# A change to a kernel

A Trainium2 kernel in raw Bass. Each change is traced through the code before it is run; then its result is given, and at the end why.

## The inputs

From the reference program:

~~~python
D_MODEL = 1024
BATCH = 1
SEQ = 512
DEPTH = 2
CTX_LEN = 256
GRID_W = 64
N_MOD = 9
ATTN_WIDTH = 512
CONV_WIDTH = 256
FOURIER_WIDTH = 256
MIX_WIDTH = ATTN_WIDTH + CONV_WIDTH + FOURIER_WIDTH
N_HEADS = 4
HEAD_DIM = 64
V_DIM = 2 * HEAD_DIM
QK_WIDTH = N_HEADS * 2 * HEAD_DIM
V_WIDTH = N_HEADS * V_DIM
ATTN_IN = 2 * QK_WIDTH + V_WIDTH
CONV_IN = 2 * CONV_WIDTH
IN_WIDTH = ATTN_IN + CONV_IN + FOURIER_WIDTH
CONV_K = 31
FOURIER_GROUPS = 4
FOURIER_GDIM = FOURIER_WIDTH // FOURIER_GROUPS
D_FF = 2816
ROPE_BASE = 10000.0
ROT_AXIS = HEAD_DIM // 2
Q_BLOCK = 128
EPS = 1e-6
kernel_name = "hybrid_diffattn_conformer_fnet_macaron_dit"
~~~

The reference program's inputs, by name, type and shape:

~~~text
x: float32 [1, 512, 1024]
c: float32 [1, 1024]
ctx: float32 [1, 256, 1024]
c_ctx: float32 [1024]
w_ada: float32 [2, 1024, 9216]
b_ada: float32 [2, 9216]
g_ffn1: float32 [2, 1024]
g_mix: float32 [2, 1024]
g_ffn2: float32 [2, 1024]
w_ffn1_gate: float32 [2, 1024, 2816]
w_ffn1_up: float32 [2, 1024, 2816]
w_ffn1_down: float32 [2, 2816, 1024]
w_ffn2_gate: float32 [2, 1024, 2816]
w_ffn2_up: float32 [2, 1024, 2816]
w_ffn2_down: float32 [2, 2816, 1024]
w_in: float32 [2, 1024, 2304]
lambda_q1: float32 [2, 64]
lambda_k1: float32 [2, 64]
lambda_q2: float32 [2, 64]
lambda_k2: float32 [2, 64]
g_subln: float32 [2, 128]
w_dw: float32 [2, 31, 256]
b_dw: float32 [2, 256]
g_conv_ln: float32 [2, 256]
b_conv_ln: float32 [2, 256]
w_pw: float32 [2, 256, 256]
b_pw: float32 [2, 256]
w_fourier: float32 [2, 256, 256]
b_fourier: float32 [2, 256]
w_out: float32 [2, 1024, 1024]
g_final: float32 [1024]
~~~

## The kernel

This version passes the check below. Parts that the changes do not touch are left out, as marked.

~~~python
import math
from contextlib import ExitStack
import numpy as np
import concourse.bass as bass
from concourse import mybir
DEPTH = 2
D = 1024
LAT, CTX = 512, 256
TOK = LAT + CTX
KD = D // 128
FF = 2816
GW = 256
NG = FF // GW
HEADS = 4
# ... lines 15 to 20 left out
EPS = 1e-6
GRID_W = 64
RING = 3
# ... lines 24 to 62 left out
def units_of(l):
    return [(h, s, t) for h in range(HEADS) for s in range(len(mix_segs(l))) for t in range(mix_segs(l)[s][1] // 128)]
def score_slots(l):
    out, n, busy_until = [], 0, [0, 0, 0]
    for i, (h, s, t) in enumerate(units_of(l)):
        mine = [(n + k) % 3 for k in range(2 if s == 0 else 1)]
        n += len(mine)
        out.append((mine, max(busy_until[x] for x in mine)))
        for k, x in enumerate(mine):
            busy_until[x] = 2 * i + (k + 1 if s == 0 else 2)
    return out
# ... lines 74 to 80 stand in the diff
    n = len(units_of(l))
    return range(attention_steps(l)[-1] - OT_LAG + 1, n)
def units_before(l):
    return sum(len(units_of(x)) for x in range(l))
def segs_before(l):
    return sum(len(mix_segs(x)) for x in range(l))
def last_unit(l, h, s):
    return max(i for i, u in enumerate(units_of(l)) if u[:2] == (h, s))
OUT_ORDER = (2, 3, 0, 1)
class Plan:
# ... lines 91 to 102 left out
    def slot(self, key, bank=None):
        if bank is None:
            bank = self.bank
            self.bank = (bank + 1) % 8
        self.slots[key] = (self.n, bank, self.uses[bank])
        self.n += 1
        self.uses[bank] += 1
# ... lines 110 to 141 left out
        after = (1, 3, 4, 6)[f]
# ... lines 143 to 180 left out
    def mix(self, l):
        ms = mix_segs(l)
        ns = len(ms)
        nt = sum(n for _, n in ms) // 128
# ... lines 185 to 234 left out
        u = units_of(l)
        self.before_att.append(list(self.uses))
        for i in attention_steps(l):
            if 0 <= i - OT_LAG < len(u):
                self.slot(("OT", l, i - OT_LAG), 6)
            if i < len(u):
                self.slots[("score", l, i)] = (self.n, None, None)
                self.n += 1
            if 0 <= i - T_LAG < len(u):
                self.slot(("T", l, i - T_LAG, 0), 6)
            if 0 <= i - O_LAG < len(u):
                self.slot(("O", l, i - O_LAG), 7)
# ... lines 247 to 253 stand in the diff
        for v, s in out_order(l):
            for c in range(2):
                self.slot(("out", l, 2 * v + c, s))
                if (v, c, s) == (2, 0, seg_order(3 * l + 2)[1]):
                    self.slot(("stat", 3 * l + 2, seg_order(3 * l + 2)[0]))
            self.used(("out", l, v), ("out", l, 2 * v + 1, s))
        self.slot(("stat", 3 * l + 2, seg_order(3 * l + 2)[1]))
# ... lines 261 to 277 left out
def trunk(nc, a):
    F, R = mybir.dt.float32, mybir.dt.float32r
# ... lines 280 to 282 left out
    with ctx:
        used = [0]
        used[0] = (nc.sbuf_base + 31) // 32 * 32
        def at(name, shape, dt, offset):
            return nc.alloc_sbuf_tensor_at(name, shape, dt, offset=offset, align_bytes=4)
# ... lines 288 to 293 left out
        h_hi = sb("h_hi", [128, KD, TOK], R)
# ... lines 295 to 302 left out
        ident = sb("ident", [128, 128])
# ... lines 304 to 312 left out
        gsub = sb("gsub", [128, DEPTH])
        epsc = sb("epsc", [128, 1])
        neglam = sb("neglam", [128, DEPTH])
# ... lines 316 to 318 left out
        rs = sb("rs", [128, 2, 2])
        M = (used[0] + 31) // 32 * 32
        S3 = 4 * TOK
# ... lines 322 to 331 left out
        side_raw = [at(f"side_raw{i}", [128, 2, 512], F, M + 14 * S3 + 4096 * i) for i in range(2)]
        side_acc = at("side_acc", [128, 2, 512], F, M + 14 * S3 + 8192)
        side_col = at("side_col", [128, 8, 32], F, M + 12 * S3)
        ada_places = [h_at, h_at + 4 * TILE, h_at + 8 * TILE, h_lo_at, h_lo_at + 4 * TILE, h_lo_at + 8 * TILE,
                      w_hi_at + 8 * TILE, w_lo_at + 8 * TILE, M + 14 * S3]
        ada_homes = [(b, half) for b in BEFORE for half in range(2)] + [(5, 1)]
        ada_buf = {key: at(f"ada_buf{i}", [128, TILE], F, ada_places[i]) for i, key in enumerate(ada_homes)}
        sel = at("sel", [128, 2], F, M + 9 * S3 + 1024)
        lamw = at("lamw", [128, 4], F, sums_at)
        xnat = at("xnat", [128, TOK // 128, D], F, M)
        vstage = at("vstage", [128, 3, 128], F, M + 10 * S3)
        tapstage = at("tapstage", [128, 128], F, M + 9 * S3 + 1024 + 64)
        lamv = at("lamv", [128, DEPTH, 4, HD], F, M + 10 * S3 + 2048)
        lamp = at("lamp", [128, HD], F, M + 10 * S3 + 2048 + 2048)
        part = at("part", [128, 2, 512], F, M + 14 * S3 + 8192)
        kT = at("kT", [128, HEADS, TOK], F, M)
        qT = at("qT", [128, HEADS, TOK], F, M + 4 * S3)
        vN = at("vN", [128, TOK // 128, QKW], F, M + 8 * S3)
        xN = at("xN", [128, TOK // 128, CONVW], F, M + 12 * S3)
        yline = at("yline", [128, 2, LINE], F, M + 14 * S3)
        acc_at = M + 14 * S3 + 4 * 2 * LINE
        acc = at("acc", [128, 2, LINE - 2 * HALF], F, (acc_at + 31) // 32 * 32)
        e0 = at("e0", [128, 3, TOK], F, M + 12 * S3)
        zT = at("zT", [128, 2, 2, TOK], F, h_lo_at)
        fT = at("fT", [128, 2, TOK], F, M + 12 * S3)
        krope = at("krope", [128, LAT], F, M + 12 * S3)
        csq = at("csq", [128, 2, TOK], F, h_at + 4 * S3)
# ... lines 359 to 375 stand in the diff
        ps = ctx.enter_context(nc.psum_tensor("ps", [128, 8, 512], F))
        pflat = ps[:].rearrange("p b n -> p (b n)")
        def sem(name):
            return ctx.enter_context(nc.semaphore(name))
        products = sem("products")
        bank_free = [sem(f"bank_free{b}") for b in range(8)]
        raw_landed = [sem(f"raw_landed{i}") for i in range(RING)]
# ... lines 383 to 417 left out
        osq_done = sem("osq_done")
        o_scaled = sem("o_scaled")
        head_hi_done = sem("head_hi_done")
        max_done = sem("max_done")
        exp_done = sem("exp_done")
# ... lines 423 to 429 left out
        def lin(value, key, g, it):
# ... lines 431 to 433 left out
            step = value(key(g + 2)) - v
# ... lines 435 to 439 left out
        def wait_products(eng, key, g=None, it=None):
            eng.wait_ge(products, number(key) if g is None else lin(number, key, g, it))
        def wait_bank(pe, key, g=None, it=None):
            k0 = key if g is None else key(g)
            use = plan.slots[k0][2]
            if use or it is not None:
                pe.wait_ge(bank_free[plan.slots[k0][1]], use if g is None else lin(lambda k: plan.slots[k][2], key, g, it))
        def wait_freed(eng, key, g=None, it=None):
            k0 = key if g is None else key(g)
            eng.wait_ge(bank_free[plan.slots[k0][1]], freed(key) if g is None else lin(freed, key, g, it))
        def bank_of(key):
            return plan.slots[key][1]
        def pt(key, n=512):
            return ps[:, plan.slots[key][1], 0:n]
# ... lines 454 to 480 left out
        def load_sizes(key):
            dst = raw_of(key)
            k = key[0]
            if k == "ada":
                _, l, b, half = key
# ... lines 486 to 518 left out
        def _(sp):
# ... lines 520 to 522 left out
            sp.dma_start(ident[:], a["ident"]).then_inc(ident_landed, 16)
# ... lines 524 to 562 left out
            def in_loop(f, k, g, it):
                key = (k, f, g)
                old, later = plan.tiles[plan.raw[key] - RING], plan.tiles[plan.raw[(k, f, g + 2)] - RING]
                was, step = plan.split[old] + 1, plan.split[later] - plan.split[old]
                sp.wait_ge(w_split, it * step + was)
# ... lines 568 to 589 left out
            while i < len(order):
# ... lines 591 to 610 left out
                if key[0] == "U" and key[2] == 0:
                    f = key[1]
                    if f == 1:
                        wait_products(sp, ("OT", 0, len(units_of(0)) - 1))
# ... lines 615 to 629 left out
        def _(pool):
            nc.gpsimd.memset(ones[:], 1.0).then_inc(pool_const, 1)
            nc.gpsimd.memset(epsc[:], EPS).then_inc(pool_const, 1)
            def split(key):
# ... lines 634 to 636 left out
                nc.gpsimd.tensor_tensor(w_lo[n % RING][:], raw_of(key)[:], w_hi[n % RING][:].bitcast(F), ALU.subtract)\
                    .then_inc(w_split, 1)
            made = [0]
            def step(ins):
                ins.then_inc(pool_step, 1)
                made[0] += 1
            def settle():
# ... lines 644 to 693 stand in the diff
                for s, j in square_order(q):
                    if q % 3 == 2 and (s, j) == (seg_order(q)[1], 6):
                        for key in POOL_SPLITS[q]:
                            split(key)
                    if j == 0:
                        continue
                    o, n = PIECES[s][:2]
# ... lines 701 to 703 left out
                    nc.gpsimd.tensor_tensor(sqsum[:, o:o + n], sqsum[:, o:o + n], sq[:, j % 2, o:o + n], ALU.add)\
# ... lines 705 to 715 left out
        def _(pe):
# ... lines 717 to 720 left out
            def stat(q, s):
# ... lines 722 to 724 left out
                mm(pt(("stat", q, s), n), ones[:], sqsum[:, o:o + n], start=True, stop=True).then_inc(products, 1)
            def ada(blocks):
                pe.wait_ge(cpad_ready, 4)
                for n, b in enumerate(blocks):
# ... lines 729 to 750 left out
                    last.then_inc(products, 1)
# ... lines 752 to 754 left out
            def turn(b):
# ... lines 756 to 762 left out
                last.then_inc(products, 1)
            def ffn(f):
                q = NORM_OF[f]
                ss = segs_of(q)
                def gate_up(g, it=None):
                    for c in range(2):
                        for w in "gu":
# ... lines 770 to 772 left out
                            for s, (o, n) in enumerate(ss):
# ... lines 774 to 778 left out
                                last.then_inc(products, 1)
                def gate_up_first():
                    wait_split(("G", f, 0))
                    first, second = seg_order(q)
                    for s in (first, second):
                        o, n = PIECES[s][:2]
                        for ws, cs_ in (("g", (0, 1)), ("u", (0, 1))) if s == first else (("gu", (0,)), ("gu", (1,))):
# ... lines 786 to 790 left out
                            for k in range(KD):
# ... lines 792 to 794 left out
                                for c in cs_:
                                    for w in ws:
# ... lines 797 to 800 left out
                                        if k == KD - 1:
                                            last.then_inc(products, 1)
                        if f == 0 and s == 1:
                            ada(BETWEEN)
                def down(g, it=None):
# ... lines 806 to 809 left out
                    for j, s in down_order(len(ss)):
# ... lines 811 to 816 left out
                        last.then_inc(products, 1)
                        if (j, s) == (SIDE_AT, len(ss) - 1):
                            side(g + 1, it)
                def side(g, it=None):
# ... lines 821 to 830 left out
                    last.then_inc(products, 1)
# ... lines 832 to 846 left out
                for s in (first, second):
                    o, n = PIECES[s][:2]
                    for j in range(KD):
# ... lines 850 to 854 left out
                        last.then_inc(products, 1)
# ... lines 856 to 859 left out
            def columns(key, outs, q):
                wait_split(key)
                wh, wl = wk(key, KD)
                for slot, col, (o, n) in outs:
# ... lines 864 to 867 left out
                    last.then_inc(products, 1)
            def rows(key, slots):
                wait_split(key)
                wh, wl = wk(key, KD)
                for t, slot in slots:
                    wait_bank(pe, slot)
                    for k in range(KD):
                        last = mm3(pt(slot, 256), h_hi[:, k, 128 * t:128 * t + 128], h_lo[:, k, 128 * t:128 * t + 128],
                                   wh[:, k, :], wl[:, k, :], k == 0, k == KD - 1)
                    last.then_inc(products, 1)
            def keys_first(l):
# ... lines 879 to 881 left out
                for s, heads in ((1, range(HEADS)), (0, (0, 1)), (0, (2, 3))):
# ... lines 883 to 885 left out
                    for k in range(KD):
# ... lines 887 to 890 left out
                        for h in heads:
                            wh, wl = wk(("K", l, h // 2), KD)
                            col = 128 * (h % 2)
                            last = mm3(pt(("K", l, h, s), n), wh[:, k, col:col + 128], wl[:, k, col:col + 128],
                                       h_hi[:, k, o:o + n], h_lo[:, k, o:o + n], k == 0, k == KD - 1)
                            if k == KD - 1:
                                last.then_inc(products, 1)
# ... lines 898 to 904 stand in the diff
                q = 3 * l + 1
                keys_first(l)
                for c in range(2):
                    columns(("conv", l, c), [(("conv" + w, l, c, s), 128 if w == "g" else 0, ms[s])
                                             for w in "ga" for s in range(ns)], q)
                for v in range(2):
                    columns(("Q", l, v), [(("Q", l, 2 * v + c, s), 128 * c, ms[s]) for c in range(2) for s in range(ns)], q)
                for v in range(2):
                    rows(("V", l, v), [(t, ("V", l, v, t)) for t in range(TOK // 128)])
                rows(("four", l), [(t, ("X", l, t)) for t in range(sum(n for _, n in ms) // 128)])
# ... lines 915 to 917 left out
                for v, s in out_order(l):
# ... lines 919 to 923 left out
                    for slots in ((outs,) if v == 0 else ((x,) for x in outs)):
                        for slot, _ in slots:
                            wait_bank(pe, slot)
                        for i, k in enumerate(order):
                            if v == 0 and k >= 6:
                                wait_freed(pe, ("Fo", l, k - 6, s))
# ... lines 930 to 937 stand in the diff
                            for slot, col in slots:
                                last = mm3(pt(slot, n), wh[:, k, col:col + 128], wl[:, k, col:col + 128],
                                           h_hi[:, k, o:o + n], x_lo[:, k, o:o + n], i == 0, i == KD - 1)
                                if i == KD - 1:
                                    last.then_inc(products, 1)
                        if slots[0][0] == ("out", l, 4, seg_order(q + 1)[1]):
                            stat(q + 1, seg_order(q + 1)[0])
            def fourier(l):
                ms = mix_segs(l)
                ns = len(ms)
                nt = sum(n for _, n in ms) // 128
                before = 2 * segs_before(l)
                small = raw_of(("W", l))[:].rearrange("p (i k n) -> p i k n", i=4, k=2)
                def conv_mean():
                    pe.wait_ge(acc_ready, 2 * (l + 1))
                    for s, (o, n) in enumerate(ms):
                        ao = 0 if s == 0 else C_CTX - HALF
                        wait_bank(pe, ("mean", l, s))
                        for c in range(2):
                            last = mm(pt(("mean", l, s), n), ones[:], acc[:, c, ao:ao + n], start=(c == 0), stop=(c == 1))
                        last.then_inc(products, 1)
                def conv_var():
                    pe.wait_ge(csq_done, before + 2 * ns)
                    wait_bank(pe, ("var", l))
                    for t in range(nt):
                        for c in range(2):
                            last = mm(ps[:, bank_of(("var", l)), t:t + 1], csq[:, c, 128 * t:128 * t + 128], ones[:, 0:1],
                                      start=(c == 0), stop=(c == 1), skip_group_check=True)
                    last.then_inc(products, 1)
                def conv_spread():
                    pe.wait_ge(diag_ready, sum(n for x in range(l) for _, n in mix_segs(x)) // 128 + nt)
                    for s, (o, n) in enumerate(ms):
# ... lines 970 to 973 left out
                        last.then_inc(products, 1)
                def point_wise():
                    for p in range(2):
                        for s, (o, n) in enumerate(ms):
# ... lines 978 to 983 left out
                            last.then_inc(products, 1)
# ... lines 985 to 989 left out
                wait_freed(pe, ("X", l, nt - 1))
                wait_freed(pe, ("X", l, nt - 2))
                for j in range(2):
                    for w in "CS":
                        big = raw_of((w, l))[:].rearrange("p (k n) -> p k n", k=4)
                        for s, (o, n) in enumerate(ms):
# ... lines 996 to 1002 left out
                            last.then_inc(products, 1)
# ... lines 1004 to 1006 left out
                for j in range(2):
                    for s, (o, n) in enumerate(ms):
# ... lines 1009 to 1013 left out
                        last.then_inc(products, 1)
                for p in range(2):
                    for s, (o, n) in enumerate(ms):
# ... lines 1017 to 1022 left out
                        last.then_inc(products, 1)
                point_wise()
            def attention(l):
# ... lines 1026 to 1030 left out
                for b in range(6):
                    pe.wait_ge(bank_free[b], plan.before_att[l][b])
                for i in attention_steps(l):
                    if 0 <= i - OT_LAG < len(us):
                        turn_o(l, i - OT_LAG)
                    if i < len(us):
                        h, s, t = us[i]
                        if t == 0 and s == 0:
                            pe.wait_ge(q_ready, HEADS * l + h + 1)
                            pe.wait_ge(k_ready, HEADS * l + h + 1)
                            wait_freed(pe, ("K", l, h, 1))
                        mine, need = slots[i]
                        if need:
                            pe.wait_ge(exp_done, e_before + need)
# ... lines 1045 to 1053 left out
                        last.then_inc(products, 1)
                    def turn_p(half):
# ... lines 1056 to 1062 left out
                        last.then_inc(products, 1)
                    if 0 <= i - T_LAG < len(us):
                        turn_p(0)
                    if 0 <= i - O_LAG < len(us):
# ... lines 1067 to 1074 left out
                        last.then_inc(products, 1)
                    if 0 <= i - T_LAG < len(us) and us[i - T_LAG][1] == 0:
                        turn_p(1)
                pe.wait_ge(exp_done, e_before + 2 * len(us))
            def turn_vector(i):
                wait_bank(pe, ("vec", i))
                n, src = VECTORS[i]
                nc.tensor.transpose(ps[:, bank_of(("vec", i)), 0:n], src[0:n], ident[0:n, 0:n]).then_inc(products, 1)
            pe.wait_ge(ident_landed, 16)
            for s in (1, 0):
                o, n = BOTH[s]
                pe.wait_ge(ctx_landed if s else x_landed, 16 * (n // 128))
                for j in range(KD):
# ... lines 1088 to 1092 left out
                    last.then_inc(products, 1)
# ... lines 1094 to 1102 left out
            for i, t in enumerate(OUT_ORDER):
                pe.wait_ge(y_done, KD * (i // 2 + 1))
                for half in range(2):
# ... lines 1106 to 1110 left out
                    last.then_inc(products, 1)
        act_fn = nc.scalar.activation
# ... lines 1113 to 1119 left out
        def _(act):
            steps = [0]
            def split(key, g=None, it=None):
# ... lines 1123 to 1125 left out
                if s >= RING:
# ... lines 1127 to 1129 left out
                    else:
                        step = number(plan.lastuse[split_keys[plan.split[key(g + 2)] - RING]]) - number(old)
                        act.wait_ge(products, number(old) if it is None else it * step + number(old))
                act_fn(w_hi[s % RING][:], raw_of(k0)[:], ACT.Copy).then_inc(w_hi_done, 1)
# ... lines 1134 to 1140 left out
            def root(q, s):
# ... lines 1142 to 1144 left out
                act_fn(std[:, o:o + n], pt(key, n), ACT.Sqrt, bias=epsc[:], scale=1.0 / D).then_inc(bank_free[bank_of(key)], 1)
            def high(q, s, js=range(KD)):
                o, n, v = PIECES[s]
                for j in js:
                    act.wait_ge(t_done, hcount(q, j, s))
                    act_fn(h_hi[:, j, o:o + n], tn_of(q)[:, j % 2, o:o + n], ACT.Identity,
                           bias=mod[:, q // 3, 24 * (q % 3) + j, v:v + 1], scale=1.0).then_inc(h_hi_done, 1)
            def ada(blocks):
                for b in blocks:
# ... lines 1154 to 1170 left out
                    act_fn(part[:, n % 2, :], pt(key), ACT.Copy).then_inc(bank_free[bank_of(key)], 1)
            def ffn(f, nxt):
                ss = segs_of(NORM_OF[f])
                def hidden(g, it=None):
                    pieces = sorted(last_slots(f)) if g == 0 else range(len(ss))
                    for c in range(2):
                        for s, (o, n) in [(s, PIECES[s][:2]) for s in pieces]:
                            wait_products(act, lambda x: ("g", f, x, c, s), g, it)
                            act_fn(sil[:, c, o:o + n], pt(("g", f, g, c, s), n), ACT.Silu)\
                                .then_inc(bank_free[bank_of(("g", f, g, c, s))], 1)
# ... lines 1181 to 1184 left out
                        act_fn(hid_hi[:, g % 2, c, 0:last_o], prod[:, c, 0:last_o], ACT.Copy).then_inc(hid_hi_done, 1)
# ... lines 1186 to 1221 left out
            def mix(l):
                ms = mix_segs(l)
                ns = len(ms)
                def copy(key, dst, n, scale=1.0):
                    wait_products(act, key)
                    act_fn(dst, pt(key, n), ACT.Copy, scale=scale).then_inc(bank_free[bank_of(key)], 1)
                nt = sum(n for _, n in ms) // 128
                def sigmoids(c):
                    for s, (o, n) in enumerate(ms):
# ... lines 1231 to 1233 left out
                        act_fn(yline[:, c, at0:at0 + n], pt(key, n), ACT.Sigmoid).then_inc(bank_free[bank_of(key)], 1)
# ... lines 1235 to 1259 left out
                act.wait_ge(q_ready, HEADS * (l + 1))
# ... lines 1261 to 1266 left out
                for s, (o, n) in enumerate(ms):
                    ao = 0 if s == 0 else C_CTX - HALF
                    wait_freed(act, ("mean", l, s))
                    for c in range(2):
                        act_fn(csq[:, c, o:o + n], acc[:, c, ao:ao + n], ACT.Square).then_inc(csq_done, 1)
# ... lines 1272 to 1274 left out
                act_fn(cvar[:, 0:nt], pt(key, nt), ACT.Identity, bias=epsc[:], scale=1.0 / CONVW).then_inc(bank_free[bank_of(key)], 1)
# ... lines 1276 to 1280 left out
                for s, (o, n) in enumerate(ms):
                    ao = 0 if s == 0 else C_CTX - HALF
                    wait_freed(act, ("cb", l, s))
                    for c in range(2):
                        act_fn(acc[:, c, ao:ao + n], acc[:, c, ao:ao + n], ACT.Silu,
                               bias=vcol[:, l, b0 + c:b0 + c + 1], scale=vcol[:, l, g0 + c:g0 + c + 1]).then_inc(cs_done, 1)
                def biased(kind, name, chunk0, p, s):
# ... lines 1288 to 1291 left out
                    act_fn(h_hi[:, chunk0 + p, o:o + n], pt(key, n), ACT.Identity,
                           bias=vcol[:, l, col:col + 1], scale=1.0).then_inc(mix_hi_done, 1)
# ... lines 1294 to 1299 left out
                us = units_of(l)
                u_before = units_before(l)
                slots = score_slots(l)
                def copy_p(u, half):
# ... lines 1304 to 1306 left out
                    act_fn(pT[:, u % 2, k0:k0 + n, :], ps[:, 6, 0:128 * n].rearrange("p (k n) -> p k n", k=n),
                           ACT.Copy).then_inc(bank_free[6], 1)
                def exponent(i, st):
                    h, s, t = us[i]
                    mine = slots[i][0]
                    act.wait_ge(max_done, maxima_before(l, i) + (st + 1 if s == 0 else 1))
                    dst = e0[:, i % 3] if st == 0 else e1[:, i % 2]
                    if s == 0:
                        dst = dst.rearrange("p (b n) -> p b n", b=2)
                        src = ps[:, 2 * mine[st]:2 * mine[st] + 2, 0:384]
                    else:
# ... lines 1318 to 1334 stand in the diff
                    if 0 <= i - O_LAG - 1 < len(us):
                        square_o(i - O_LAG - 1)
                    if 0 <= i - T_LAG < len(us):
                        copy_p(i - T_LAG, 0)
                    if i < len(us):
                        exponent(i, 0)
                    if 0 <= i - T_LAG < len(us) and us[i - T_LAG][1] == 0:
                        copy_p(i - T_LAG, 1)
# ... lines 1343 to 1366 left out
            def take_vector(i, dst):
                wait_products(act, ("vec", i))
                act_fn(dst, ps[:, bank_of(("vec", i)), 0:VECTORS[i][0]], ACT.Copy).then_inc(bank_free[bank_of(("vec", i))], 1)
# ... lines 1370 to 1373 left out
            for v in range(2):
                act_fn(cpad[:, :, v], ccol[:, v, :], ACT.Silu).then_inc(cpad_ready, 1)
                act_fn(ccol[:, v, :], ccol[:, v, :], ACT.Silu).then_inc(cpad_ready, 1)
            ada(BEFORE)
            act.wait_ge(lam_dot, 1)
            act_fn(lamw[:, 0:2 * DEPTH], lamw[:, 0:2 * DEPTH], ACT.Exp).then_inc(lam_exp, 1)
# ... lines 1380 to 1390 left out
            for i, t in enumerate(OUT_ORDER):
                if i >= 2:
                    act.wait_ge(out_landed[i % 2], 16 * (i // 2))
                for half in range(2):
                    key = ("xout", t, half)
                    wait_products(act, key)
                    act_fn(onat[:, i % 2, 512 * half:512 * half + 512], pt(key), ACT.Copy)\
                        .then_inc(bank_free[bank_of(key)], 1)
        dve_ = nc.vector
        tt, stt = dve_.tensor_tensor, dve_.scalar_tensor_tensor
        @block.vector
        def _(dve):
            steps = [0]
            def step(ins):
                ins.then_inc(dve_step, 1)
                steps[0] += 1
                return steps[0]
            def settle(back=0):
                if steps[0] - back > 0:
                    dve.wait_ge(dve_step, steps[0] - back)
            def split(key, g=None, it=None):
# ... lines 1412 to 1416 left out
                tt(w_lo[s % RING][:], raw_of(k0)[:], w_hi[s % RING][:].bitcast(F), ALU.subtract).then_inc(w_split, 1)
# ... lines 1418 to 1422 left out
            def scaled(q, s, js=range(KD)):
                o, n, v = PIECES[s]
                for j in js:
                    if j >= 2:
                        dve.wait_ge(h_ready, hcount(q, j - 2, s))
                    stt(out=tn_of(q)[:, j % 2, o:o + n], in0=xT[:, j, o:o + n], scalar=amul[:, q // 3, q % 3, j, v:v + 1],
                        in1=rstd[:, o:o + n], op0=ALU.mult, op1=ALU.mult).then_inc(t_done, 1)
# ... lines 1430 to 1433 left out
            def low(q, s, j):
                o, n, v = PIECES[s]
                dve.wait_ge(h_hi_done, hcount(q, j, s))
                stt(out=h_lo[:, j, o:o + n], in0=tn_of(q)[:, j % 2, o:o + n], scalar=mod[:, q // 3, 24 * (q % 3) + j, v:v + 1],
                    in1=h_hi[:, j, o:o + n].bitcast(F), op0=ALU.add, op1=ALU.subtract).then_inc(h_ready, 1)
            def ada(blocks):
                for b in blocks:
                    key = ("adaT", 0, b)
                    wait_products(dve, key)
                    dve_.tensor_copy(mod[:, 0, 4 * b:4 * b + 4, :],
                                     ps[:, bank_of(key), 0:8].rearrange("p (j v) -> p j v", v=2)).then_inc(bank_free[bank_of(key)], 1)
# ... lines 1445 to 1467 left out
            def ffn(f):
# ... lines 1469 to 1490 left out
                def side_end(g, it=None):
# ... lines 1492 to 1499 left out
                    dve_.transpose(side_col[:].rearrange("p j n -> p (j n)"), ps[:, bank_of(key(g)), 0:256])\
                        .then_inc(bank_free[bank_of(key(g))], 1)
# ... lines 1502 to 1505 left out
                def hidden(g, it=None):
                    pieces = sorted(last_slots(f)) if g == 0 else range(len(ss))
                    side(g, (0, 1), it)
                    for c in range(2):
# ... lines 1510 to 1514 left out
                        for s, (o, n) in [(s, PIECES[s][:2]) for s in pieces]:
                            wait_freed(dve, lambda x: ("g", f, x, c, s), g, it)
                            wait_products(dve, lambda x: ("u", f, x, c, s), g, it)
                            tt(prod[:, c, o:o + n], sil[:, c, o:o + n], pt(("u", f, g, c, s), n), ALU.mult)\
                                .then_inc(bank_free[bank_of(("u", f, g, c, s))], 1)
# ... lines 1520 to 1523 left out
                def add(g, js, it=None):
                    for j, s in down_order(len(ss)):
# ... lines 1526 to 1529 left out
                        stt(out=xT[:, j, o:o + n], in0=pt(("d", f, g, j, s), n), scalar=gate[:, f // 2, i, j, s:s + 1],
                            in1=xT[:, j, o:o + n], op0=ALU.mult, op1=ALU.add)\
                            .then_inc(bank_free[bank_of(("d", f, g, j, s))], 1)
                def add_one(j, s):
# ... lines 1534 to 1536 left out
                    stt(out=xT[:, j, o:o + n], in0=pt(key, n), scalar=gate[:, f // 2, i, j, v:v + 1],
                        in1=xT[:, j, o:o + n], op0=ALU.mult, op1=ALU.add).then_inc(bank_free[bank_of(key)], 1)
# ... lines 1539 to 1581 left out
                if q == 3 * DEPTH:
# ... lines 1583 to 1585 left out
                    for s in (first, second):
# ... lines 1587 to 1589 left out
                        for j in range(KD):
                            stt(out=xT[:, j, o:o + n], in0=xT[:, j, o:o + n], scalar=ccol[:, 2, j:j + 1],
                                in1=rstd[:, o:o + n], op0=ALU.mult, op1=ALU.mult).then_inc(y_done, 1)
# ... lines 1593 to 1604 left out
            def mix(l):
# ... lines 1606 to 1615 left out
                def rotate(x, h, done, before):
# ... lines 1617 to 1621 left out
                    tt(x[:, h, 0:LAT], x[:, h, 0:LAT], krope[:], ALU.add).then_inc(done, 1)
                def rotate_k(h):
                    wait_freed(dve, ("K", l, h, 0))
                    if h:
                        dve.wait_ge(k_ready, HEADS * l + h)
                    rotate(kT, h, k_ready, HEADS * l + h)
                def rotate_q(h):
                    for s in range(ns):
                        wait_freed(dve, ("Q", l, h, s))
                    if h:
                        dve.wait_ge(q_ready, HEADS * l + h)
                    else:
                        dve.wait_ge(k_ready, HEADS * (l + 1))
                    rotate(qT, h, q_ready, HEADS * l + h)
                def glu(c):
                    for s, (o, n) in enumerate(ms):
# ... lines 1638 to 1641 left out
                        tt(yline[:, c, at0:at0 + n], pt(key, n), yline[:, c, at0:at0 + n], ALU.mult)\
                            .then_inc(bank_free[bank_of(key)], 1)
# ... lines 1644 to 1696 left out
                def biased_low(kind, name, chunk0, before, p, s):
# ... lines 1698 to 1701 left out
                    stt(out=h_lo[:, chunk0 + p, o:o + n], in0=pt(key, n), scalar=vcol[:, l, col:col + 1],
                        in1=h_hi[:, chunk0 + p, o:o + n].bitcast(F), op0=ALU.add, op1=ALU.subtract)\
                        .then_inc(bank_free[bank_of(key)], 1)
                for s, (o, n) in enumerate(ms):
# ... lines 1706 to 1709 left out
                    for c in range(2):
# ... lines 1711 to 1714 left out
                        else:
                            ins.then_inc(bank_free[bank_of(key)], 1)
                for s, (o, n) in enumerate(ms):
# ... lines 1718 to 1723 left out
                    for c in range(2):
                        ins = tt(acc[:, c, ao:ao + n], pt(key, n), acc[:, c, ao:ao + n], ALU.mult)
                        if c == 0:
                            step(ins)
                        else:
                            ins.then_inc(bank_free[bank_of(key)], 1)
# ... lines 1730 to 1735 left out
                def maximum(i):
# ... lines 1737 to 1739 left out
                    if s == 0:
                        for st in range(2):
                            dve_.reduce_max(nb[:, p, st:st + 1], ps[:, 2 * mine[st]:2 * mine[st] + 2, 0:384], AX.XY,
                                            negate=True).then_inc(max_done, 1)
                    else:
                        dve_.reduce_max(nb[:, p, :], ps[:, 2 * mine[0]:2 * mine[0] + 2, 0:CTX], AX.X,
                                        negate=True).then_inc(max_done, 1)
                def combine(i):
# ... lines 1748 to 1768 stand in the diff
                    if i < len(us):
                        maximum(i)
                    if 1 <= i <= len(us):
                        combine(i - 1)
                    if 0 <= i - O_LAG < len(us):
                        take_o(i - O_LAG)
                    if i in (5, 8, 11):
                        split(("out", l, (5, 8, 11).index(i)))
                def add_out(j, s):
# ... lines 1778 to 1780 left out
                    stt(out=xT[:, j, o:o + n], in0=pt(key, n), scalar=gate[:, l, 1, j, v:v + 1], in1=xT[:, j, o:o + n],
                        op0=ALU.mult, op1=ALU.add).then_inc(bank_free[bank_of(key)], 1)
# ... lines 1783 to 1800 left out
            dve_.memset(cpad[:], 0.0).then_inc(pad_zeroed, 1)
            def take_tokens(s):
                o, n = BOTH[s]
                for j in range(KD):
                    key = ("xin", s, j)
                    wait_products(dve, key)
                    dve_.tensor_copy(xT[:, j, o:o + n], pt(key, n)).then_inc(bank_free[bank_of(key)], 1)
# ... lines 1808 to 1850 left out
SEED = float(0x5F3759DF)
# ... lines 1852 to 1900 left out
~~~

## The check

Each version is built for the chip and then run in the instruction-level simulator with its race detector on. The run must end, and the outputs must be finite and agree with the reference within bounds. A version can fail by a data race, a semaphore race, a deadlock, NaN or inf, wrong values, a read of memory that it has not written, or a refusal by the build. The simulator fills memory that was never written with NaN and refuses most reads of bytes that still belong to an earlier tile.

## Change 1, to the kernel above

~~~diff
--- before.py
+++ after.py
@@ -74,7 +74,8 @@
 def maxima_before(l, i):
     return sum(2 if s == 0 else 1 for x in range(l) for h, s, t in units_of(x)) \
         + sum(2 if s == 0 else 1 for h, s, t in units_of(l)[:i])
-T_LAG, O_LAG, OT_LAG = 2, 3, 6
+T_LAG, O_LAG, OT_LAG = 2, 3, 9
+BATCH = 4
 def attention_steps(l):
     return range(len(units_of(l)) + O_LAG)
 def late_units(l):
@@ -247,7 +248,7 @@
             if 0 <= i - T_LAG < len(u) and u[i - T_LAG][1] == 0:
                 self.slot(("T", l, i - T_LAG, 1), 6)
         for i in late_units(l):
-            self.slot(("OT", l, i), 6)
+            self.slot(("OT", l, i), 6 + i % 2)
         self.bank = 0
         for v in range(4):
             self.tile(("out", l, v))
@@ -359,17 +360,17 @@
         diag = at("diag", [128, TOK // 128, 128], F, M + 14 * S3)
         pT = at("pT", [128, 2, TOK // 128, 128], F, h_lo_at)
         e1 = at("e1", [128, 2, TOK], F, h_lo_at + 2 * S3)
-        onorm = at("onorm", [128, 4, 128], F, M + 15 * S3)
-        col_at = M + 15 * S3 + 2048
-        esum = at("esum", [128, 8, 2], F, col_at)
-        ratio = at("ratio", [128, 8], F, col_at + 64)
-        osq = at("osq", [128, 8], F, col_at + 96)
-        oscale = at("oscale", [128, 8], F, col_at + 128)
-        nt_x = at("nt_x", [128, 8], F, col_at + 160)
-        nt_t = at("nt_t", [128, 8], F, col_at + 192)
-        nt_y = at("nt_y", [128, 8], F, col_at + 224)
-        cvar = at("cvar", [128, 8], F, col_at + 256)
-        ojunk = at("ojunk", [128, 2, 128], F, col_at + 320)
+        onorm = at("onorm", [128, 8, 128], F, M + 15 * S3)
+        col_at = M + 15 * S3 + 4096
+        esum = at("esum", [128, 16, 2], F, col_at)
+        ratio = at("ratio", [128, 8], F, col_at + 128)
+        osq = at("osq", [128, 8], F, col_at + 160)
+        nt_p = at("nt_p", [128, 8], F, col_at + 192)
+        nt_x = at("nt_x", [128, 8], F, col_at + 224)
+        nt_t = at("nt_t", [128, 8], F, col_at + 256)
+        nt_y = at("nt_y", [128, 8], F, col_at + 288)
+        cvar = at("cvar", [128, 8], F, col_at + 320)
+        ojunk = at("ojunk", [128, 2, 128], F, col_at + 384)
         a_lo = at("a_lo", [128, HEADS, TOK], R, M + 4 * S3)
         tn_out = at("tn_out", [128, 2, TOK], F, M)
         onat = at("onat", [128, 2, D], F, M + 14 * S3)
@@ -644,50 +645,57 @@
                 pool.wait_ge(pool_step, made[0])
             ts, ptt = nc.gpsimd.tensor_scalar, nc.gpsimd.tensor_tensor
             I32 = mybir.dt.int32
+            def inverse_root(x, y, t, p):
+                step(ts(y.bitcast(I32), x.bitcast(I32), -0.5, SEED, ALU.mult, ALU.add))
+                settle()
+                step(ptt(t, y, y, ALU.mult))
+                settle()
+                step(ptt(t, t, x, ALU.mult))
+                settle()
+                step(ts(p, t, 3.0, -10.0, ALU.mult, ALU.add))
+                settle()
+                step(ptt(p, p, t, ALU.mult))
+                settle()
+                step(ts(p, p, 0.125, 1.875, ALU.mult, ALU.add))
+                settle()
+                step(ptt(y, y, p, ALU.mult))
+                settle()
+                step(ptt(t, y, y, ALU.mult))
+                settle()
+                step(ptt(t, t, x, ALU.mult))
+                settle()
+                step(ts(t, t, -0.5, 1.5, ALU.mult, ALU.add))
+                settle()
+                step(ptt(y, y, t, ALU.mult))
+                settle()
             def conv_scales(l):
                 nt = sum(n for _, n in mix_segs(l)) // 128
-                x, y, t = cvar[:, 0:nt], nt_y[:, 0:nt], nt_t[:, 0:nt]
                 wait_freed(pool, ("var", l))
-                step(ts(y.bitcast(I32), x.bitcast(I32), -0.5, SEED, ALU.mult, ALU.add))
-                for _ in range(3):
-                    settle()
-                    step(ptt(t, y, y, ALU.mult))
-                    settle()
-                    step(ptt(t, t, x, ALU.mult))
-                    settle()
-                    step(ts(t, t, -0.5, 1.5, ALU.mult, ALU.add))
-                    settle()
-                    step(ptt(y, y, t, ALU.mult))
-                settle()
+                inverse_root(cvar[:, 0:nt], nt_y[:, 0:nt], nt_t[:, 0:nt], nt_p[:, 0:nt])
                 for i in range(nt):
                     ts(diag[:, i, :], ident[:], nt_y[:, i:i + 1], None, ALU.mult).then_inc(diag_ready, 1)
-            def head_scale(l, u):
-                i = u % 8
-                x, y, t = nt_x[:, i:i + 1], nt_y[:, i:i + 1], nt_t[:, i:i + 1]
-                s0 = esum[:, i, 0:1]
-                pool.wait_ge(osq_done, units_before(l) + u + 1)
-                step(ts(t, s0, s0, EPS, ALU.mult, ALU.mult))
+            def head_scales(l, b):
+                u0 = BATCH * b
+                i = u0 % 8
+                x, y, t, p = (z[:, i:i + BATCH] for z in (nt_x, nt_y, nt_t, nt_p))
+                s0 = esum[:, u0 % 16:u0 % 16 + BATCH, 0]
+                pool.wait_ge(exp_done, 2 * (units_before(l) + u0 + BATCH))
+                step(ptt(x, s0, s0, ALU.mult))
                 settle()
-                step(ts(x, osq[:, i:i + 1], 1.0 / 128, t, ALU.mult, ALU.add))
+                step(ts(x, x, 128.0 * EPS, None, ALU.mult))
                 settle()
-                step(ts(y.bitcast(I32), x.bitcast(I32), -0.5, SEED, ALU.mult, ALU.add))
-                for n in range(3):
-                    settle()
-                    step(ts(t, y, y, x, ALU.mult, ALU.mult))
-                    settle()
-                    step(ts(t, t, -0.5, 1.5, ALU.mult, ALU.add))
-                    settle()
-                    if n < 2:
-                        step(ts(y, y, t, None, ALU.mult))
-                    else:
-                        step(ts(oscale[:, i:i + 1], y, t, None, ALU.mult))
+                pool.wait_ge(osq_done, units_before(l) + u0 + BATCH)
+                step(ptt(x, x, osq[:, i:i + BATCH], ALU.add))
                 settle()
-                ts(onorm[:, u % 4, :], onorm[:, u % 4, :], oscale[:, i:i + 1], None, ALU.mult).then_inc(o_scaled, 1)
+                inverse_root(x, y, t, p)
+                for u in range(u0, u0 + BATCH):
+                    ts(onorm[:, u % 8, :], onorm[:, u % 8, :], nt_y[:, u % 8:u % 8 + 1], math.sqrt(128.0), ALU.mult, ALU.mult)\
+                        .then_inc(o_scaled, 1)
             for q in range(3 * DEPTH + 1):
                 if q % 3 == 2:
                     conv_scales(q // 3)
-                    for u in range(len(units_of(q // 3))):
-                        head_scale(q // 3, u)
+                    for b in range(len(units_of(q // 3)) // BATCH):
+                        head_scales(q // 3, b)
                 for key in POOL_SPLITS.get(q, ()):
                     if q % 3 != 2:
                         split(key)
@@ -898,7 +906,7 @@
             def turn_o(l, u):
                 wait_bank(pe, ("OT", l, u))
                 pe.wait_ge(o_scaled, units_before(l) + u + 1)
-                nc.tensor.transpose(ps[:, 6, 0:128], onorm[:, u % 4, :], ident[:]).then_inc(products, 1)
+                nc.tensor.transpose(pt(("OT", l, u), 128), onorm[:, u % 8, :], ident[:]).then_inc(products, 1)
             def mix(l):
                 ms = mix_segs(l)
                 ns = len(ms)
@@ -930,8 +938,8 @@
                             elif v == 0 and k >= 4:
                                 wait_freed(pe, ("pw", l, k - 4, s))
                             elif v == 0:
-                                if k == HEADS - 1 and s == 0:
-                                    for u in late_units(l):
+                                if k in (0, HEADS - 1) and s == 0:
+                                    for u in late_units(l)[0:2] if k == 0 else late_units(l)[2:]:
                                         turn_o(l, u)
                                 wait_freed(pe, ("OT", l, last_unit(l, k, s)))
                             x_lo = a_lo if k < HEADS else h_lo
@@ -1318,17 +1326,17 @@
                         dst = dst[:, 0:CTX]
                         src = ps[:, 2 * mine[0] + st, 0:CTX]
                     act_fn(dst, src, ACT.Exp, bias=nb[:, i % 2, st:st + 1], scale=1.0,
-                           accum_out=esum[:, i % 8, st:st + 1]).then_inc(exp_done, 1)
+                           accum_out=esum[:, i % 16, st:st + 1]).then_inc(exp_done, 1)
                 def square_o(u):
                     wait_freed(act, ("O", l, u))
                     if u_before + u >= 2:
                         act.wait_ge(osq_done, u_before + u - 1)
-                    act_fn(ojunk[:, u % 2, :], onorm[:, u % 4, :], ACT.Square, accum_out=osq[:, u % 8:u % 8 + 1]).then_inc(osq_done, 1)
+                    act_fn(ojunk[:, u % 2, :], onorm[:, u % 8, :], ACT.Square, accum_out=osq[:, u % 8:u % 8 + 1]).then_inc(osq_done, 1)
                 def head_high(u):
                     h, s, t = us[u]
                     o = ms[s][0] + 128 * t
                     wait_products(act, ("OT", l, u))
-                    act_fn(h_hi[:, h, o:o + 128], ps[:, 6, 0:128], ACT.Copy, scale=gsub[:, l:l + 1]).then_inc(head_hi_done, 1)
+                    act_fn(h_hi[:, h, o:o + 128], pt(("OT", l, u), 128), ACT.Copy, scale=gsub[:, l:l + 1]).then_inc(head_hi_done, 1)
                 for i in range(len(us) + OT_LAG):
                     if 0 <= i - OT_LAG < len(us):
                         head_high(i - OT_LAG)
@@ -1748,21 +1756,22 @@
                     h, s, t = us[i]
                     dve.wait_ge(exp_done, 2 * (u_before + i + 1))
                     c, n = ratio[:, i % 8:i % 8 + 1], TOK if s == 0 else CTX
-                    step(dve_.reciprocal(rs[:, i % 2, 1:2], esum[:, i % 8, 1:2]))
+                    step(dve_.reciprocal(rs[:, i % 2, 1:2], esum[:, i % 16, 1:2]))
                     settle()
-                    step(dve_.tensor_scalar(c, rs[:, i % 2, 1:2], esum[:, i % 8, 0:1], neglam[:, l:l + 1], ALU.mult, ALU.mult))
+                    step(dve_.tensor_scalar(c, rs[:, i % 2, 1:2], esum[:, i % 16, 0:1], neglam[:, l:l + 1], ALU.mult, ALU.mult))
                     settle()
                     stt(out=e0[:, i % 3, 0:n], in0=e1[:, i % 2, 0:n], scalar=c, in1=e0[:, i % 3, 0:n],
                         op0=ALU.mult, op1=ALU.add).then_inc(p_ready, 1)
                 def take_o(u):
                     wait_products(dve, ("O", l, u))
-                    dve_.tensor_copy(onorm[:, u % 4, :], ps[:, 7, 0:128]).then_inc(bank_free[7], 1)
+                    dve_.tensor_copy(onorm[:, u % 8, :], ps[:, 7, 0:128]).then_inc(bank_free[7], 1)
                 def head_low(u):
                     h, s, t = us[u]
                     o = ms[s][0] + 128 * t
                     dve.wait_ge(head_hi_done, u_before + u + 1)
-                    stt(out=a_lo[:, h, o:o + 128], in0=ps[:, 6, 0:128], scalar=gsub[:, l:l + 1],
-                        in1=h_hi[:, h, o:o + 128].bitcast(F), op0=ALU.mult, op1=ALU.subtract).then_inc(bank_free[6], 1)
+                    stt(out=a_lo[:, h, o:o + 128], in0=pt(("OT", l, u), 128), scalar=gsub[:, l:l + 1],
+                        in1=h_hi[:, h, o:o + 128].bitcast(F), op0=ALU.mult, op1=ALU.subtract)\
+                        .then_inc(bank_free[bank_of(("OT", l, u))], 1)
                 for i in range(len(us) + OT_LAG):
                     if 0 <= i - OT_LAG < len(us):
                         head_low(i - OT_LAG)
~~~

### Trace

1. The hunks, in order.
 - `OT_LAG` goes 6→9, and `BATCH = 4` is new.
 - Late OT slots go to bank `6 + i % 2`.
 - The SBUF layout at `M + 15 * S3`: `onorm` 4→8 slots, `col_at` moves by 2048, `esum` 8→16 slots, `oscale` goes, `nt_p` is new, and `cvar` and `ojunk` move.
 - Pool: a shared `inverse_root`, and `head_scales` in batches of four, waiting on `exp_done` and `osq_done`.
 - PE: `turn_o` writes the planned bank from `onorm[u % 8]`; late units are turned partly at k == 0 and partly at k == 3.
 - ACT and DVE: `% 16`, `% 8` indices and `pt(("OT", ...))`.

2. The late units. With two segments, a layer has 4·(4+2) = 24 units and `attention_steps` is range(27). `late_units` is range(26−9+1, 24) = 18..23. At k == 0 PE turns 18 and 19; at k == 3 it turns 20..23. The plan lists OT 18..23 before the `out` slots, and the `out` products are counted only at i == KD−1, after the turns, so the numbering agrees if `order` visits 0 before 3 (that line is left out). With one segment there are 16 units, late 10..15; `last_unit(l, 2, 0)` is 11, which is turned at k == 0, before the wait at k == 2.

3. Does the batch make a cycle? OT u0 is turned at PE step u0+9 and needs `osq_done` for u0+3. `square_o(u0+3)` stands at ACT step u0+7, while `head_high(u0)` is at ACT step u0+9. The needed square is therefore ahead on ACT. At the tail, batch 20..23 needs `square_o(23)` at ACT step 27, behind `head_high(18)` in the same step. That one needs OT 18, which PE turns at k == 0, before it blocks for OT 20 at k == 3. OT 20 also needs bank 6 freed by `head_low(18)`, at DVE step 27, which follows `head_high(18)`. For 16 units: batch 12..15 needs ACT step 19, behind `head_high(10)`, also turned at k == 0. No cycle.

4. Banks 6 and 7. OT 19, 21 and 23 now follow O in bank 7. `wait_bank` asks for all earlier uses, `take_o` frees the O uses, and `head_low` increments `bank_free[bank_of(("OT", l, u))]`. Each use is freed before the next write, so the two freeing engines cannot meet one wait out of turn.

5. Reuse of slots. `take_o(u)` overwrites `onorm[u % 8]`, last read by `turn_o(u-8)` at PE step u+1. O(u) is at PE step u+3, with a larger `products` number, and `take_o` waits for it; matmuls complete in program order according to the Trainium skill's TensorE page. Pool and ACT accesses to u−8 precede that transpose through `o_scaled` and `osq_done`. `osq[u % 8]` is rewritten at ACT step u+12, after `head_high(u+2)` at step u+11, which needed u's batch. `esum[i % 16]` is rewritten at step u+16, after `head_high(u+6)`. These hold.

6. The arithmetic. With t = x·y², p = (3t−10)·t·0.125 + 1.875 is a valid third-order step for the inverse root, followed by a Newton step. x = 128·EPS·s0² + osq, scaled by sqrt(128), matches the old factor. The operands are SBUF ones on Pool with [128, 4] shapes, and `nt_y` is written before the scaling reads it.

7. The layout, in bytes from M, S3 = 4·768 = 3072. `diag` takes 43008..46080. `onorm` now takes 46080..50176. `col_at` is 50176: `esum` 50176..50304, `nt_p` 50368, `nt_x` 50400, `nt_t` 50432, `nt_y` 50464, `cvar` 50496..50528, and `ojunk` 50560..51584. Formerly `cvar` was at 48384 and everything ended at 49472.

8. What else lies there? `yline` starts at 43008 and takes 8·LINE bytes; `acc` follows at `M + 14 * S3 + 4 * 2 * LINE`, rounded up to 32. The line defining LINE is left out, but the printed uses bound it: `acc` has `LINE - 2 * HALF` columns, the context starts at `C_CTX - HALF`, and a 31-tap filter has 15 columns of halo. 15+512+15+256+15 gives 813, or 828 with a doubled gap. With 813, `acc` begins at 49536; with 828, at 49632. The old block ended at 49472, just below either. To miss the new block, LINE would have to be about 1072, far above 768 tokens plus halos.

9. Is `acc` live while the moved columns are written? In `mix`, ACT squares `acc` into `csq`, PE forms `var`, and then ACT writes `cvar[:, 0:nt]`. Pool afterwards writes `nt_y`, `nt_t` and now `nt_p` in `conv_scales`, and makes `diag`. Only then does `conv_spread` run, with DVE doing `tt(acc[:, c, ao:ao + n], pt(key, n), acc[:, c, ao:ao + n], ALU.mult)` and ACT the Silu. So the centred `acc` must survive those writes. With LINE 813, `cvar` falls on `acc[:, 0, 240:246]`, `nt_y` on 232:238, `nt_t` on 224:230 and `nt_p` on 208:214. Those latent positions then hold variances, roots and polynomial terms in place of centred convolution outputs, in both layers.

10. Would the detector call it a race? `cvar` is written after ACT's reads for `csq` and after `var` products, which wait for `csq_done`. Pool waits for `wait_freed(pool, ("var", l))`. DVE's multiply takes the `cb` product, which PE makes only after all of `diag_ready`, hence after Pool's settled steps. The overlap is ordered, so stale content simply gets replaced. The values are finite: the variance has EPS added, and the root is finite.

11. Does the other new overlap matter? `onorm` and `esum` also cross `acc`, but they are first written in attention. `exponent` waits on `max_done`, from scores that PE issues after `point_wise`, so `acc` is dead by then. `e0` ends at 15·S3, short of `onorm`.

12. Weighing. The schedule, banks and ring depths close. The layout does not: `cvar` and the Pool scratch land inside live `acc`, on every schedule, and about two dozen token columns of 128 channels get wrong convolution values that flow through the pointwise and output projections into the residual. The forecast is finite wrong values; the remaining doubt is the unseen LINE and the size of the bounds.

Verdict before the run: it gives wrong values (chance of passing: 12 in 100).

### Result

The version read memory that it had not written, or went out of bounds.

~~~text
RuntimeError: Attempt to read data for sbuf tensor acc_114 (id: 71) accessed memory that's potentially conflicting with
  - nt_p_127 (line 288, 
~~~

## Trying a fix

Steps 7 to 9 found this: the refused read is of `acc`, and the message names `nt_p`, placed at 50368 by the raised `col_at`; the text is cut after line 288. The convolution columns need their old bytes below `acc`; only the attention-time `onorm` may lie over it.

~~~diff
--- before.py
+++ after.py
@@ -361,6 +361,6 @@
         pT = at("pT", [128, 2, TOK // 128, 128], F, h_lo_at)
         e1 = at("e1", [128, 2, TOK], F, h_lo_at + 2 * S3)
-        onorm = at("onorm", [128, 8, 128], F, M + 15 * S3)
-        col_at = M + 15 * S3 + 4096
+        col_at = M + 15 * S3 + 2048
+        onorm = at("onorm", [128, 8, 128], F, col_at + 384)
         esum = at("esum", [128, 16, 2], F, col_at)
         ratio = at("ratio", [128, 8], F, col_at + 128)
@@ -371,5 +371,5 @@
         nt_y = at("nt_y", [128, 8], F, col_at + 288)
         cvar = at("cvar", [128, 8], F, col_at + 320)
-        ojunk = at("ojunk", [128, 2, 128], F, col_at + 384)
+        ojunk = at("ojunk", [128, 2, 128], F, M + 15 * S3)
         a_lo = at("a_lo", [128, HEADS, TOK], R, M + 4 * S3)
         tn_out = at("tn_out", [128, 2, TOK], F, M)
~~~

The columns now take 48128..48480 from M, inside the old block that ended at 49472, so `conv_scales` no longer touches `acc`. `ojunk` takes 46080..47104 and `onorm` 48512..52608, which crosses `acc` only after `point_wise` and `side_acc` only outside attention, likely. New risks are an unseen tenant or ordering there, and a fault in the batched schedule or the late OT units that this read hid. Passing is more likely than not. Chance of passing: 77 in 100.

The patched version passed the check.

The run confirms that the layout was the fault that stopped the check, and that the batches and late units pass; it was not run on a chip. The patch cures the fault and gives up nothing of the change. "only the attention-time `onorm`" is false: `esum` and `ojunk` are also first written in attention. "likely" rests on left-out lines.

## Why change 1 failed

The deciding rule is the stated check: most reads of bytes that still belong to an earlier tile are refused, this read of `acc` among them, however well the writes are ordered. Before the change, the whole block ended below `acc`, by the bound on the left-out LINE in step 8, so no order against `acc` was needed. By the code a chip would be harmed as well (not run): the ScalarE `cvar` and the Pool results replace live convolution values.

The trace in hindsight. Steps 7 to 9 found the real fault, `nt_p` included. The error lies in steps 10 and 12. Step 10 concluded "The overlap is ordered, so stale content simply gets replaced", and step 12 took "finite wrong values" from it. That assumed the simulator would let the read of `acc` return the Pool's bytes and leave the verdict to the comparison. `nt_p` and `acc` are separate `at(...)` allocations over the same bytes, so the refused read stops the run before any output is compared.

Step 9's widths are those of a layer with two segments. If layer 1 has one segment of 16 units (`mix_segs` is left out), its nt is 4 and each overlap there is four columns, not six; "about two dozen" in step 12 would then be sixteen for that layer. The patched version passed with the schedule, banks and ring depths unchanged, which agrees with the verdict of steps 3 to 5.

To carry over. When a grown buffer pushes hand-placed scratch columns upward, compare each column's new byte range with every tile live at its write. An ordered overwrite of a differently named live tile is, under this check, for most reads a refused read rather than wrong values.
